# A change to a kernel

A Trainium2 kernel in raw Bass. Each change is traced through the code before it is run; then its result is given, and at the end why.

## The inputs

From the reference program:

~~~python
D_MODEL = 1024
BATCH = 1
SEQ = 512
DEPTH = 1
NORM_EPS = 1e-6
N_MOD = 6
RW_HEADS = 8
RW_HEAD_DIM = 64
RW_WIDTH = RW_HEADS * RW_HEAD_DIM
RW_DECAY_LORA = 64
RW_AAA_LORA = 64
RW_GATE_LORA = 128
RW_GN_EPS = 64e-5
RW_COLS = 3 * RW_WIDTH + RW_DECAY_LORA + RW_AAA_LORA + RW_GATE_LORA
NSA_HEADS = 8
NSA_KV_GROUPS = 2
NSA_HPG = NSA_HEADS // NSA_KV_GROUPS
NSA_HEAD_DIM = 64
NSA_WIDTH = NSA_HEADS * NSA_HEAD_DIM
NSA_KV_WIDTH = NSA_KV_GROUPS * NSA_HEAD_DIM
NSA_N_BRANCH = 3
NSA_COLS = NSA_WIDTH + 6 * NSA_KV_WIDTH + NSA_N_BRANCH * NSA_HEADS
CMP_LEN = 32
CMP_STRIDE = 16
CMP_RATIO = CMP_LEN // CMP_STRIDE
CMP_HIDDEN = 256
SEL_BLK = 64
SEL_RATIO = SEL_BLK // CMP_STRIDE
SEL_TOPN = 16
WINDOW = 512
Q_BLK = 128
ROPE_THETA = 10000.0
MASK_NEG = -1e30
SEL_FORCE = 1e9
N_BRANCHES = 2
MERGE_COLS = N_BRANCHES * D_MODEL
IN_COLS = RW_COLS + NSA_COLS + MERGE_COLS
N_EXPERT_GROUPS = 4
EXPERTS_PER_GROUP = 8
N_EXPERTS = N_EXPERT_GROUPS * EXPERTS_PER_GROUP
~~~

The reference program's inputs, by name, type and shape:

~~~text
x: float32 [1, 512, 1024]
c: float32 [1, 1024]
w_ada: float32 [1, 1024, 6144]
b_ada: float32 [1, 6144]
norm_mix_g: float32 [1, 1024]
w_in: float32 [1, 1024, 5144]
rwkv_mu: float32 [1, 1792]
rwkv_w0: float32 [1, 512]
rwkv_w2: float32 [1, 64, 512]
rwkv_a0: float32 [1, 512]
rwkv_a2: float32 [1, 64, 512]
rwkv_g2: float32 [1, 128, 512]
rwkv_kk: float32 [1, 512]
rwkv_ka: float32 [1, 512]
rwkv_rk: float32 [1, 8, 64]
rwkv_ln_w: float32 [1, 512]
rwkv_ln_b: float32 [1, 512]
cmp_pe_k: float32 [1, 32, 64]
cmp_w1_k: float32 [1, 2048, 256]
cmp_w2_k: float32 [1, 256, 64]
cmp_pe_v: float32 [1, 32, 64]
cmp_w1_v: float32 [1, 2048, 256]
cmp_w2_v: float32 [1, 256, 64]
p_rwkv: float32 [1, 512, 1024]
p_nsa: float32 [1, 512, 1024]
w_out: float32 [1, 1024, 1024]
norm_ffn_g: float32 [1, 1024]
w_router_grp: float32 [1, 1024, 4]
b_router_grp: float32 [1, 4]
w_router_exp: float32 [1, 1024, 32]
b_router_exp: float32 [1, 32]
moe_w_gate: float32 [1, 32, 1024, 512]
moe_w_up: float32 [1, 32, 1024, 512]
moe_w_down: float32 [1, 32, 512, 1024]
norm_final_g: float32 [1024]
~~~

## The kernel

This version passes the check below. Parts that the changes do not touch are left out, as marked.

~~~python
from contextlib import ExitStack
import numpy as np
import concourse.bass as bass
from concourse import mybir
P = 128
D = 1024
T = 512
NT = T // P
KD = D // P
RW = 512
HEADS = 8
HD = 64
# ... lines 13 to 17 left out
IN_COLS = GATE0 + 2 * D
# ... lines 19 to 22 left out
EH = 512
HALF = P // 2
NPAIR = E // 2
OVER = 2 * T // HALF - 1
NBLK = NPAIR + OVER
# ... lines 28 to 35 stand in the diff
I32 = mybir.dt.int32
U32 = mybir.dt.uint32
ALU = mybir.AluOpType
ACT = mybir.ActivationFunctionType
AX = mybir.AxisListType.X
def constants():
    f = np.float32
    i = np.arange(P)
    parts = {}
    parts["ident"] = np.eye(P)
    parts["incl"] = (i[:, None] <= i[None, :])
    parts["strict"] = (i[:, None] < i[None, :])
    half_of = np.arange(HD)
    for n in range(6):
        m = 1 << n
        same = (i[:, None] % HD // (2 * m)) == (half_of[None, :] // (2 * m))
        parts[f"lvl{n}"] = same & (i[:, None] % (2 * m) < m) & (half_of[None, :] % (2 * m) >= m)
    parts["lvlid"] = i[:, None] % HD == half_of[None, :]
    head_of = np.arange(RW) // HD
    parts["headsums"] = (head_of.reshape(CT, P).T[:, :, None] == np.arange(HEADS)).reshape(P, CT * HEADS)
    parts["headspread"] = (i[:, None] == head_of[None, :])
    parts["headsel"] = (i[:, None] // HD == np.arange(2)[None, :])
    parts["causal"] = np.where(i[None, :] <= i[:, None], 0.0, NEG)
    parts["ones"] = np.ones((P, P))
# ... lines 60 to 66 left out
    parts["ccos"] = np.tile(cos[end].T, (4, 1)) * f(0.5)
    parts["csin"] = np.concatenate([-sin[end].T, sin[end].T] * 2) * f(0.5)
    seen = np.concatenate([end, [T]])[None, :] <= np.arange(T)[:, None]
    parts["cmask"] = tile(np.where(seen, 0.0, NEG))
    parts["cseen"] = tile(seen.any(1, keepdims=True).astype(f))
    parts["expert"] = np.broadcast_to(np.arange(E), (P, E))
    parts["expert_down"] = np.broadcast_to(E - np.arange(E), (P, E))
    parts["group_down"] = np.broadcast_to(NG - np.arange(NG), (P, NG))
    parts["group_down_of"] = np.broadcast_to(NG - np.arange(E) // EG, (P, E))
    parts["iota"] = np.broadcast_to(i, (P, P))
    parts["place"] = i[:, None]
    parts["tile_of"] = np.broadcast_to(np.tile(np.arange(NT), 2), (P, 2 * NT))
    late = lambda k: 2 if k == "headspread" else 1 if k.startswith("lvl") else 0
    at, cols, n, common = {}, [], 0, 0
    for k in sorted(parts, key=late):
        at[k] = (n, n + parts[k].shape[1])
        n += parts[k].shape[1]
        common = common if late(k) else n
        cols.append(parts[k].astype(f))
    return np.concatenate(cols, 1), at, common
def stream_units(A):
    ada = A["w_ada"][0].rearrange("(p k) n -> p k n", k=KD)
    win = A["w_in"][0].rearrange("(p k) n -> p k n", k=KD)
    units = []
    def ada_unit(u):
        units.append((f"ada{u}", [(0, P, (KD, 512), ada[:, :, 512 * u:512 * u + 512])]))
# ... lines 93 to 100 stand in the diff
    ada_unit(5)
    win_unit("zr3", 1536, 256)
    ada_unit(6)
    win_unit("q", NSA0, 512)
    ada_unit(7)
    win_unit("kcvc", NSA0 + 512, 256)
    ada_unit(8)
    win_unit("kv", NSA0 + 768, 512)
    for u in (9, 10, 11):
        ada_unit(u)
    for j in range(2):
        for b in range(2):
            win_unit(f"zg{b}{j}", GATE0 + D * b + 512 * j, 512)
    for name in ("k", "v"):
        units.append((f"w1{name}", [(0, P, (16, 256), A[f"cmp_w1_{name}"][0].rearrange("(l q) f -> q l f", q=P))]))
    units.append(("p_rwkv", [(0, P, (4, D), A["p_rwkv"][0].rearrange("(j p) n -> p j n", j=4))]))
    p_nsa = A["p_nsa"][0].rearrange("(g j d) n -> g d j n", g=2, j=4)
    units.append(("p_nsa", [(HD * g, HD, (4, D), p_nsa[g]) for g in range(2)]))
    wo = A["w_out"][0].rearrange("(p k) n -> p k n", k=KD)
    for h in range(2):
        units.append((f"wo{h}", [(0, P, (4, D), wo[:, 4 * h:4 * h + 4, :])]))
    return units
def build(nc, A, out):
    consts_np, at, NC = constants()
    units = stream_units(A)
    index = {name: n for n, (name, _) in enumerate(units)}
    NU = len(units)
# ... lines 128 to 134 stand in the diff
    fills[R2 - 1] += 1
    fills[0] += 1
    with ExitStack() as top:
        stage_sems = []
        def sem(name):
            stage_sems.append(nc.alloc_semaphore(name))
            return stage_sems[-1]
# ... lines 142 to 151 left out
        cst = sb("cst", [P, NC])
        ones_bf = sb("ones_bf", [P, P], BF16)
        strict_bf = sb("strict_bf", [P, P], BF16)
        mod = sb("mod", [P, 6, D])
        ps = top.enter_context(nc.psum_tensor("ps", [P, 8, 512], F32))
        gates_dram = nc.dram_tensor("gates_dram", [2, T, D], F32).ap()
        u2_dram = nc.dram_tensor("u2_dram", [T, D], F32).ap()
        y_dram = nc.dram_tensor("y_dram", [NBLK * P, D], F32).ap()
        def C(name):
            a, b = at[name]
            return cst[:, a:b]
# ... lines 163 to 168 stand in the diff
            return ring_slot(where[index[name]])[:, 0:k * n].rearrange("p (k n) -> p k n", k=k)
        def need(eng, name):
            n = index[name]
            eng.wait_ge(unit_in[where[n]], arrived[n])
        def give_back(eng, name):
            eng.sem_inc(unit_free[where[index[name]]], 1)
        def load_units(eng, first, last):
# ... lines 176 to 184 stand in the diff
        class Chain:
            def __init__(self, eng, s):
                self.eng, self.s, self.n = eng, s, 0
            def __call__(self, ins):
# ... lines 189 to 191 left out
        def norm_mod(ctx, tag, src, u, uT, g_row, junk, shift, scale, keep_rows):
            s_sq, s_sc, s_rt, s_u, s_uT, s_ev, s_row = (sem(f"{tag}_{x}") for x in
# ... lines 194 to 199 left out
            def square(eng, i):
                if i:
                    eng.wait_ge(s_sq, i)
                eng.activation(junk, src[:, i, :], ACT.Square, accum_out=ss[:, i:i + 1]).then_inc(s_sq, 1)
            def mean(eng, a, b):
                eng.wait_ge(s_sq, b)
                eng.tensor_scalar(ms[:, a:b], ss[:, a:b], 1.0 / D, 1e-6, ALU.mult, ALU.add).then_inc(s_sc, b - a)
# ... lines 207 to 231 left out
            def evacuate(eng, i):
                for b in range(2):
                    eng.wait_ge(s_uT, 2 * i + b + 1)
                    eng.activation(uT[:, 4 * b:4 * b + 4, P * i:P * i + P],
                                   ps[:, (2 * i + b) % 4, :].rearrange("p (k t) -> p k t", k=4),
                                   ACT.Copy).then_inc(s_ev, 1)
# ... lines 238 to 263 left out
        early = alloc(attn, "early", [P, 2 * NT * (P + 1) + 2 * T])
# ... lines 265 to 268 left out
        csil = alloc(stage1, "csil", [P, KD])
# ... lines 270 to 276 left out
        acc = alloc(stage1, "acc", [P, 2, 512])
# ... lines 278 to 291 left out
        hx, h1, h2, h3 = (acc[:, 0, P * n:P * n + 4 * NCMP] for n in range(4))
        hidk = acc[:, 1, 0:4 * NCMP].rearrange("p (t g n) -> p t g n", t=2, g=2)
        hidv = vrep[:, :].rearrange("p (t g j n) -> p t g j n", t=2, g=2, j=4)
        kr = [acc[:, 1, P + 32 * n:P + 32 * n + NCMP] for n in range(2)]
# ... lines 296 to 307 left out
        s_c, s_h, s_small = sem("s_c"), sem("s_h"), sem("s_small")
        s_csig, s_dve, s_bf, s_par, s_parT = sem("s_csig"), sem("s_dve"), sem("s_bf"), sem("s_par"), sem("s_parT")
        s_acc, s_modp, s_mod, s_zp, s_ze, s_zbz, s_shift = (sem(f"s_{x}") for x in
            "acc modp mod zp ze zbz shift".split())
        c_ld, c_pe, c_kc, c_blk, c_g1, c_th, c_h, c_kT, c_dve, c_v0 = (
            sem(f"c_{n}") for n in "ld pe kc blk g1 th h kT dve v0".split())
        s_gd = [sem(f"s_gd{n}") for n in range(2)]
        (w_ld, w_th, w_kk, w_sq, w_ss, w_lp, w_e, w_rk, w_use, w_b, w_A, w_rn, w_pool, w_job,
# ... lines 316 to 321 stand in the diff
        ztiles += [("q", "q", i, 0) for i in range(NT)]
        ztiles += [("T", "kcvc", ZT_TILES + t, P * t) for t in range(2)]
        ztiles += [("kv", "kv", i, 0) for i in range(NT)]
        ztiles += [("gl", None, i, 0) for i in range(NT)]
        zg0 = len(ztiles)
        ztiles += [("zg", f"zg{b}{j}", i, 0) for j in range(2) for b in range(2) for i in range(NT)]
        last_of = {u: n for n, (_, u, _, _) in enumerate(ztiles) if u}
        ada_at, u = [], 4
        for _, name, _, _ in ztiles:
            ada_at.append([])
            while u < 12 and index[f"ada{u}"] < (index[name] if name else NU) + RP - 1:
                ada_at[-1].append(u)
# ... lines 334 to 339 left out
        job_at = {(kind, c): k for k, (_, kind, c) in enumerate(jobs)}
        by_act = [sum(kind in "HVWAU" for _, kind, _ in jobs[:k + 1]) for k in range(len(jobs))]
        by_dve = [sum(kind in "SBPKC" for _, kind, _ in jobs[:k + 1]) for k in range(len(jobs))]
        def jobs_after(n, kinds):
            return [(k, kind, c) for k, (at_, kind, c) in enumerate(jobs) if at_ == n and kind in kinds]
        def side(k):
            return ps[:, 6 + k % 2, :]
        scan_at, outs_at, exp_at = ({a: c for c, a in enumerate(t)} for t in
                                    ((18, 20, 22, 28), (19, 21, 23, 29), (18, 20, 22, 28)))
        with nc.Block() as block:
            @block.sync
# ... lines 351 to 360 stand in the diff
                for parity in range(2):
                    for g in range(2):
                        sp.dma_start(kc2[HD * parity:HD * parity + HD, :, g, 0:T - parity],
                                     kcvc[HD * g:HD * g + HD, :, parity:T]).then_inc(c_kc, 16)
                load_units(sp, index["w1k"], index["w1v"] + 1)
# ... lines 366 to 368 left out
            def _(pool):
                link = Chain(pool, w_pool)
                pool.dma_start(gcol[:, :], A["norm_mix_g"][0].rearrange("(p k) -> p k", k=KD)).then_inc(s_small, 16)
                pool.dma_start(bcol[:, :, :], A["b_ada"][0, 0:2 * D].rearrange("(s p k) -> p s k", s=2, k=KD))\
# ... lines 373 to 375 left out
                row = 0
                for name in ("rwkv_mu", "rwkv_w0", "rwkv_a0", "rwkv_kk", "rwkv_ka"):
                    v = A[name].rearrange("a (t p) -> (a t) p", p=P)
                    pool.dma_start(parr[row:row + v.shape[0], :], v).then_inc(s_par, 16)
# ... lines 380 to 388 stand in the diff
                pool.dma_start(lora[0:HD, :], A["rwkv_w2"][0]).then_inc(w_ld, 16)
                pool.dma_start(lora[HD:P, :], A["rwkv_a2"][0]).then_inc(w_ld, 16)
                for n, name in enumerate(("k", "v")):
                    pool.dma_start(pe_rows[:, n, :], A[f"cmp_pe_{name}"][0].rearrange("(l q) d -> l (q d)", q=2))\
# ... lines 393 to 413 left out
                for i in range(NT):
                    pool.wait_ge(s_ze, 21 + i)
                    for b in range(2):
                        k = kv[:, i, 256 * b:256 * b + 128].rearrange("p (h d) -> p h d", d=32)
                        kh = kv[:, i, 256 * b:256 * b + 128].rearrange("p (g c d) -> p g c d", c=2, d=32)
                        t, s_ = (rope_k[:, x_, :].rearrange("p (h d) -> p h d", d=32) for x_ in range(2))
# ... lines 420 to 423 left out
                        link(pool.tensor_tensor(s_, k, sin, ALU.mult))
# ... lines 425 to 429 left out
                for n in range(2):
                    for half in range(2):
                        for g in range(2):
                            src = kc2[:, n, g, :].rearrange("p (m r x) -> p r m x", r=8, x=2)
                            link(pool.tensor_tensor(blk[n][:, 8 * half:8 * half + 8, g, :],
                                                    src[:, :, half:half + NCMP, 0],
                                                    peT[:, n, 8 * half:8 * half + 8].unsqueeze(2)
                                                    .to_broadcast([P, 8, NCMP]), ALU.add))
                    pool.sem_inc(c_blk, 1)
                pool.wait_ge(c_ld, 96)
            @block.scalar
            def _(act):
                act.wait_ge(s_c, 32)
                act.activation(csig[:, :], crow[:, :], ACT.Sigmoid).then_inc(s_csig, 1)
                act.wait_ge(s_h, 16)
                for i in range(NT):
                    if i:
                        act.wait_ge(x_sq, i)
# ... lines 448 to 453 stand in the diff
                    act.wait_ge(x_T, n + 1)
                    act.activation(uT[:, 4 * b:4 * b + 4, P * i:P * i + P],
                                   ps[:, n % 4, :].rearrange("p (k t) -> p k t", k=4), ACT.Copy).then_inc(x_ev, 1)
                act.wait_ge(s_parT, 1)
                act.activation(par[:, :], ps[:, 6, 0:34], ACT.Copy).then_inc(s_mod, 1)
                nshift = 0
                for n, (kind, _, i, _) in enumerate(ztiles):
                    act.wait_ge(s_zp, n + 1)
                    src = ps[:, n % 4, :]
# ... lines 463 to 471 left out
                    elif kind == "gl":
                        dst, src = glog[:, i, :], ps[:, n % 4, 0:24]
# ... lines 474 to 482 left out
                    act.activation(dst, src, ACT.Sigmoid if kind == "zg" else ACT.Copy).then_inc(s_ze, 1)
# ... lines 484 to 503 left out
                    for k, kind, c in jobs_after(n, "HVWA"):
# ... lines 505 to 507 left out
                        elif kind == "V":
                            act.activation(vt[:, :, P * c:P * c + P], side(k).rearrange("p (i d) -> p i d", i=NT),
                                           ACT.Copy).then_inc(w_jobA, 1)
# ... lines 511 to 519 left out
                    if n in exp_at:
# ... lines 521 to 526 left out
                        act.activation(ee[:, :], logp[:, :], ACT.Exp, scale=DK).then_inc(w_e, 1)
                        lp = chunks(logp[:, :])
                        act.activation(chunks(ei[:, :]), lp[:, :, 1:], ACT.Exp, scale=-DK).then_inc(w_e, 1)
                        act.activation(e0s[:, c % 2, :], lp[:, :, 0], ACT.Exp, scale=-DK).then_inc(w_e, 1)
                    for u in ada_later[n]:
                        act.wait_ge(s_modp, u + 1)
                        act.activation(mod[:, u // 2, 512 * (u % 2):512 * (u % 2) + 512], ps[:, 4 + u % 2, :],
                                       ACT.Copy).then_inc(s_mod, 1)
                for n in range(2):
                    act.wait_ge(c_g1, n + 1)
                    act.activation(h2, h1, ACT.Tanh, scale=float(np.sqrt(2 / np.pi))).then_inc(c_th, 1)
            @block.vector
            def _(dve):
# ... lines 540 to 545 stand in the diff
                    a = acc[:, u % 2, :]
# ... lines 547 to 565 stand in the diff
                dve.wait_ge(s_small, 48)
                dve.wait_ge(s_modp, 4)
                link(dve.tensor_tensor(scol[:, :, :], ps[:, 4, 0:2 * KD].rearrange("p (s k) -> p s k", s=2), bcol[:, :, :],
                                       ALU.add))
                link(dve.scalar_tensor_tensor(scol[:, 1, :], scol[:, 1, :], 1.0, gcol[:, :], ALU.add, ALU.mult))
                dve.sem_inc(s_mod, 4)
                dve.wait_ge(x_ev, 2 * NT)
# ... lines 573 to 577 left out
                def scan_and_key(c):
                    dve.wait_ge(w_jobA, by_act[job_at["W", c]])
                    for i in range(NT):
                        link(dve.tensor_tensor_scan(wtab[:, P * i:P * i + P], C("ones"),
# ... lines 582 to 588 left out
                    dve.sem_inc(w_lp, 1)
# ... lines 590 to 608 left out
                def compressed_hidden(k, c):
                    pp = side(k)[:, 0:4 * NCMP]
                    if c == 0:
                        dve.wait_ge(s_modp, 12)
# ... lines 613 to 616 left out
                    dve.sem_inc(w_jobD, 1)
# ... lines 618 to 638 left out
                for n in range(len(ztiles) + 1):
                    kind, name, i, _ = ztiles[n] if n < len(ztiles) else ("end", None, 0, 0)
# ... lines 641 to 651 left out
                    if n == 10:
                        dve.wait_ge(w_jobA, by_act[job_at["H", 0]])
                        link(dve.tensor_scalar(norms[:, :], norms[:, :], 1e-12, None, ALU.max))
                        dve.reciprocal(norms[:, :], norms[:, :]).then_inc(w_rn, 1)
                    for k, what, c in jobs_after(n - 1, "SBPKC"):
                        dve.wait_ge(w_job, k + 1)
                        if what == "P":
# ... lines 659 to 661 left out
                            dve.sem_inc(c_pe, 1)
# ... lines 663 to 675 left out
                    for u in ada_at[n] if n < len(ztiles) else ():
                        ada(u)
                    if zg0 + 4 <= n < zg0 + 4 + NT:
# ... lines 679 to 682 left out
                        t, s_ = (v.rearrange("p (h d) -> p h d", d=32) for v in (zd[:, 0:512], wtab[:, :]))
# ... lines 684 to 687 left out
                        link(dve.tensor_tensor(s_, x_, sin, ALU.mult))
# ... lines 689 to 691 left out
            def _(pe):
                pe.wait_ge(s_const, 16)
                pe.wait_ge(s_c, 32)
                def spread_mod(u):
                    pe.wait_ge(s_acc, u + 1)
                    pe.wait_ge(s_mod, max(u, 5))
# ... lines 698 to 721 stand in the diff
                            pe.wait_ge(w_jobD, by_dve[k - 2])
                        else:
                            pe.wait_ge(w_jobA, by_act[k - 2])
                    if kind == "S":
                        pe.wait_ge(w_rn, 1)
                        ins = pe.matmul(side(k), spread[:, P * c:P * c + P], norms[:, :], start=True, stop=True)
                    elif kind == "V":
                        pe.wait_ge(s_shift, 9 + c)
                        for i in range(NT):
                            ins = pe.transpose(side(k)[:, P * i:P * i + P], vT[:, c, P * i:P * i + P], C("ident"))
# ... lines 732 to 735 left out
                    elif kind == "P":
                        pe.wait_ge(c_ld, 96)
                        for n_ in range(2):
                            ins = pe.transpose(side(k)[:, 16 * n_:16 * n_ + 16], pe_rows[:, n_, :], C("ident")[0:16, 0:16])
                    elif kind == "K":
                        w1 = "w1" + "kv"[c]
                        need(pe, w1)
                        pe.wait_ge(c_blk, c + 1)
                        for t in range(2):
                            for l in range(16):
                                ins = pe.matmul(side(k)[:, 2 * NCMP * t:2 * NCMP * (t + 1)],
                                                slot(w1, 16, 256)[:, l, P * t:P * t + P],
# ... lines 748 to 762 left out
                                                start=(t == 0), stop=(t == 1))
                    else:
                        pe.wait_ge(w_rk, c + 1)
                        for i in range(NT):
# ... lines 767 to 798 stand in the diff
                                            start=(k == 0), stop=(k == KD - 1))
                        elif kind == "gl":
                            ins = pe.matmul(ps[:, n % 4, 0:24], uT[:, k, P * i:P * i + P], wgl[:, k, :],
                                            start=(k == 0), stop=(k == KD - 1))
                        else:
                            w = slot(name, KD, 512)[:, k, :]
# ... lines 805 to 808 left out
                    if name and last_of[name] == n:
                        pe.wait_ge(s_zp, n + 1)
                        give_back(pe, name)
                    for u in ada_later[n]:
                        spread_mod(u)
                    if 6 <= n < 6 + CT:
# ... lines 815 to 821 left out
                        if c == CT - 1:
                            pe.wait_ge(w_ss, CT)
                            pe.sem_inc(w_job, 1)
# ... lines 825 to 844 left out
        (a_bf, a_qT, a_q, a_kT, a_k, a_sc, a_dve, a_cad, a_csub, a_cex, a_cp, a_cT, a_cTe, a_S, a_mx, a_ex, a_rc, a_scl, a_TR,
         a_evD, a_evA, a_PV, a_o, a_oe) = (
            sem(f"a_{n}") for n in ("bf qT q kT k sc dve cad csub cex cp cT cTe S mx ex rc scl TR "
# ... lines 848 to 850 left out
        GI = NI // CT
# ... lines 852 to 854 left out
        with nc.Block() as block:
            @block.sync
            def _(sp):
                load_units(sp, index["w1v"] + 1, index["wo0"])
            @block.gpsimd
            def _(pool):
                for t in range(NI):
                    j, i, _ = items[t]
# ... lines 863 to 870 left out
            def _(dve):
                link = Chain(dve, a_dve)
                dve.tensor_copy(causal_bf[:, :], C("causal")).then_inc(a_bf, 1)
                dve.tensor_copy(ident_bf[:, :], C("ident")).then_inc(a_bf, 1)
# ... lines 875 to 884 left out
                def compressed(step):
                    for g in range(2):
                        if step == 0:
# ... lines 888 to 891 left out
                            dve.sem_inc(a_cad, 1)
# ... lines 893 to 906 left out
                for t in range(NI + LAG):
# ... lines 908 to 913 left out
                    if 1 <= t <= NI:
                        dve.wait_ge(a_ex, t)
                        dve.reciprocal(rsum[:, (t - 1) % 4, :], rsum[:, (t - 1) % 4, :]).then_inc(a_rc, 1)
# ... lines 917 to 925 left out
            def _(act):
                for i in range(NT):
                    act.wait_ge(a_qT, i + 1)
                    act.activation(qT[:, :, P * i:P * i + P], ps[:, i, :].rearrange("p (j t) -> p j t", j=CT),
                                   ACT.Copy, scale=HD ** -0.5).then_inc(a_q, 1)
                for t in range(NI + LAG + 2):
# ... lines 932 to 945 left out
                    if 0 <= e < NI and e % 2 == 1:
# ... lines 947 to 949 left out
                        act.activation(probT[e % 2][:, :, 0:rows_of(e)], ps[:, 4:6, 0:rows_of(e)], ACT.Copy).then_inc(a_evA, 1)
                    if t == 7:
                        act.wait_ge(a_cT, 1)
                        act.activation(pcT[:, :, :], ps[:, 4:6, :], ACT.Copy).then_inc(a_cTe, 1)
                    o = (t - LAG - 1) // GI - 1
                    if o >= 0 and (t - LAG - 1) % GI == 0:
                        act.wait_ge(a_o, o + 1)
                        act.activation(ynT[:, o, :], ps[:, 6 + o % 2, :], ACT.Copy).then_inc(a_oe, 1)
            @block.tensor
            def _(pe):
                ident = C("ident")
# ... lines 961 to 1001 left out
                def weighted(t):
                    j, i, b = items[t]
                    evicted(t)
                    first, last = t % GI == 0, t % GI == GI - 1
# ... lines 1006 to 1053 left out
        q_ld, q_z, q_yc, q_sq, q_v, q_s, q_yb, q_done = (sem(f"q_{n}") for n in "ld z yc sq v s yb done".split())
# ... lines 1055 to 1110 left out
        g_gr, g_ge, g_ldA, g_ldP, g_xf0, g_xt0, g_x0, g_x0e, g_lm, g_t1, g_t1e, g_x, g_xe, g_xt, g_xte = (
            sem(f"g_{n}") for n in "gr ge ldA ldP xf0 xt0 x0 x0e lm t1 t1e x xe xt xte".split())
        g_t2, g_t2e, g_x2, g_x2e = (sem(f"g_{n}") for n in "t2 t2e x2 x2e".split())
        g_kb, g_kbe, g_w, g_we, g_u, g_ue, g_y, g_ye, g_s, g_se, g_dve, g_pool = (
            sem(f"g_{n}") for n in "kb kbe w we u ue y ye s se dve pool".split())
# ... lines 1116 to 1131 left out
        with nc.Block() as block:
            @block.sync
            def _(sp):
# ... lines 1135 to 1139 left out
            def _(pool):
                link = Chain(pool, g_pool)
                link(pool.memset(zeros[:, :], 0.0))
                pool.dma_start(y_dram[NPAIR * P:, :].rearrange("(b p) d -> p b d", p=P),
                               zeros[:, :].unsqueeze(1).to_broadcast([P, OVER, D])).then_inc(q_z, 16)
# ... lines 1145 to 1173 left out
            def _(dve):
# ... lines 1175 to 1200 left out
                def w_out(c):
# ... lines 1202 to 1205 left out
                    dve.sem_inc(g_we, 1)
                def state_out(c):
# ... lines 1208 to 1217 left out
                    dve.sem_inc(g_se, 1)
# ... lines 1219 to 1258 left out
            def _(act):
                def lower(c):
# ... lines 1261 to 1264 left out
                    act.activation(ld[c % 2][r, :, :, :], gb[c % 2][r, :, :, 1, 0:HD], ACT.Copy).then_inc(g_ldA, 1)
                lower(0)
                lower(1)
                for k in range(2):
                    for q_ in range(2):
                        act.wait_ge(g_x0, 2 * k + q_ + 1)
                        act.activation(xm[q_][:, :, :, :], wide8(2 + q_), ACT.Copy).then_inc(g_x0e, 1)
                    for n in range(1, NLV + 1):
                        for q_ in range(2):
                            act.wait_ge(g_x, nth(k, q_, n))
                            act.activation(xm[q_][:, :, :, :], wide8(2 + q_), ACT.Copy).then_inc(g_xe, 1)
                            act.wait_ge(g_xt, nth(k, q_, n))
                            if n < NLV:
                                act.activation(xt[q_][:, :, :, :], wide8(4 + q_), ACT.Copy).then_inc(g_xte, 1)
# ... lines 1279 to 1291 left out
                    for c in (2 * k, 2 * k + 1):
                        for m in range(2):
                            act.wait_ge(g_kb, 2 * c + m + 1)
                            act.activation(kb[:, m, :], ps[:, 6 + m, :], ACT.Copy).then_inc(g_kbe, 1)
                        act.wait_ge(g_u, c + 1)
                        act.activation(usb, ps[:, 2, :].rearrange("p (h d) -> p h d", h=HEADS), ACT.Copy).then_inc(g_ue, 1)
# ... lines 1298 to 1310 left out
            def _(pe):
                ident = C("ident")
                ar = zrT[:, :, :].rearrange("p t (c n) -> p t c n", c=NT)
                def gram(c, of, m, banks):
                    for j in range(2):
                        ct = 2 * m + j
                        for p_ in range(2):
                            r = halves[p_]
                            src = bt[r, ct, P * c:P * c + P] if of == "b" else zrT[r, 4 + ct, P * c:P * c + P]
# ... lines 1320 to 1391 left out
                def recur(c):
# ... lines 1393 to 1400 left out
                    for m in range(2):
                        for ct in range(CT):
                            src = (zrT[:, 4 + ct, P * c:P * c + P], bt[:, ct, P * c:P * c + P])[m]
# ... lines 1404 to 1449 left out
        q_g, q_fin, q_dve, q_pool = (sem(f"q_{n}") for n in "g fin dve pool".split())
        with nc.Block() as block:
            @block.gpsimd
            def _(pool):
                norm_bonus(pool, Chain(pool, q_pool), NT - 1)
            @block.scalar
            def _(act):
# ... lines 1457 to 1459 left out
            def _(dve):
# ... lines 1461 to 1475 left out
            def _(pe):
# ... lines 1477 to 1505 left out
        (m_yT, m_yTe, m_p, m_mg, m_mT, m_mTe, m_o, m_h, m_dve, m_h0, m_g, m_wr, m_lg) = (
            sem(f"m_{n}") for n in "yT yTe p mg mT mTe o h dve h0 g wr lg".split())
        m_gt = [sem(f"m_gt{n}") for n in range(2)]
# ... lines 1509 to 1540 left out
        r_a, r_b, r_e, r_oh, r_rk, r_dve, r_at, r_tab, r_sl, r_ov, r_row = (
            sem(f"r_{n}") for n in "a b e oh rk dve at tab sl ov row".split())
# ... lines 1543 to 1547 left out
        x_in = [sem(f"x_in{q_}") for q_ in range(2)]
        y_st = [sem(f"y_st{q_}") for q_ in range(2)]
        e_idx, e_xT, e_xe, e_g, e_sl, e_u, e_hd, e_hT, e_he, e_d, e_y = (
            sem(f"e_{n}") for n in "idx xT xe g sl u hd hT he d y".split())
        v_ld, v_idx, v_x, v_xT, v_xe, v_g, v_sl, v_hd, v_hT, v_he, v_d, v_y, v_st, v_seen = (
            sem(f"v_{n}") for n in "ld idx x xT xe g sl hd hT he d y st seen".split())
# ... lines 1554 to 1568 left out
        def load_expert(eng, kind, b):
            for half in range(2):
                s_, turns = place_of(kind, b, half)
# ... lines 1572 to 1579 left out
                else:
                    eng.wait_ge(unit_free[s_], turns + fills[s_])
                e_ = 2 * b + half
                src = dn[e_] if kind == "d" else gu["gu".index(kind)][e_]
                eng.dma_start(expert_slot(s_, 4 if kind == "d" else KD), src).then_inc(unit_in[s_], 16)
        def need_expert(eng, kind, b):
            out = []
            for half in range(2):
                s_, turns = place_of(kind, b, half)
                eng.wait_ge(unit_in[s_], 16 * turns + (total[s_] + 16))
                out.append(expert_slot(s_, 4 if kind == "d" else KD))
            return out
        def expert_done(eng, kind, b):
            for half in range(2):
                eng.sem_inc(unit_free[place_of(kind, b, half)[0]], 1)
        def wait(eng, s_, v):
            if v > 0:
                eng.wait_ge(s_, v)
# ... lines 1598 to 1605 left out
        f_in = [sem(f"f_in{n}") for n in range(2 * NT)]
        f_ld, f_eps, f_h, f_sq, f_rt, f_o, f_out, f_dve = (sem(f"f_{n}") for n in "ld eps h sq rt o out dve".split())
        out_t = out[0].rearrange("(i p) d -> i p d", p=P)
        with nc.Block() as block:
            @block.sync
            def _(sp):
# ... lines 1612 to 1632 left out
                def first():
                    sp.wait_ge(e_d, 2 * NPAIR)
                def body(v):
# ... lines 1636 to 1640 left out
                    sp.sem_inc(v_seen, 1)
# ... lines 1642 to 1650 left out
            def _(pool):
# ... lines 1652 to 1676 left out
                def first():
                    pool.wait_ge(e_xT, NPAIR)
                def body(v):
                    pool.tensor_copy(idx[:, 0:1], slots[:, bass.ds(v + NPAIR, 1)]).then_inc(v_idx, 1)
                    pool.wait_ge(v_idx, v + 1)
                    pool.sem_inc(v_seen, 1)
# ... lines 1683 to 1687 left out
                    pool.sem_inc(v_seen, 1)
# ... lines 1689 to 1699 left out
            def _(act):
# ... lines 1701 to 1725 left out
                def finish(b):
                    act.wait_ge(e_hT, b + 1)
                    wait(act, e_d, 2 * b)
                    act.activation(hdT, ps[:, 6, :].rearrange("p (j t) -> p j t", j=4), ACT.Copy).then_inc(e_he, 1)
# ... lines 1730 to 1734 left out
                def first():
# ... lines 1736 to 1751 left out
            def _(dve):
# ... lines 1753 to 1764 left out
                dve.sem_inc(unit_free[R2 - 1], 1)
# ... lines 1766 to 1824 left out
                link(dve.tensor_tensor_scan(ovi[:, :], C("ones")[:, 0:E], nov[:, :], 0.0, ALU.mult, ALU.add))
# ... lines 1826 to 1895 left out
                def first():
# ... lines 1897 to 1929 left out
            def _(pe):
                ident = C("ident")
                for n in range(NT):
                    src = yr(n)
# ... lines 1934 to 1937 left out
                def turned(m):
                    for b in range(2):
# ... lines 1940 to 1943 left out
                        src = mg[:, m, :].rearrange("t (p k) -> t k p", k=KD)
# ... lines 1945 to 1964 left out
                pe.sem_inc(unit_free[0], 1)
# ... lines 1966 to 2013 left out
                def tokens(b):
                    pe.wait_ge(x_in[b % 2], 16 * (b // 2) + 16)
                    wait(pe, e_xe, b)
                    src = xg[:, b % 2, :].rearrange("t (p k) -> t k p", k=KD)
# ... lines 2018 to 2033 left out
                def hidden(b):
                    pe.wait_ge(e_hd, b + 1)
                    wait(pe, e_he, b)
                    src = hd.rearrange("t (p j) -> t j p", j=4)
# ... lines 2038 to 2063 left out
                def first():
                    pe.wait_ge(e_y, 2 * NPAIR)
                    pe.wait_ge(e_xe, NPAIR)
                def body(v):
                    pe.wait_ge(v_x, 16 * v + 16)
                    src = xg[:, 0, :].rearrange("t (p k) -> t k p", k=KD)
# ... lines 2070 to 2080 left out
                    src = hd.rearrange("t (p j) -> t j p", j=4)
# ... lines 2082 to 2095 left out
def kernel(**inputs):
# ... lines 2097 to 2102 left out
    for name in _INS:
        a = _np.ascontiguousarray(inputs[name])
        arrays[f"in_{name}_dram"] = a
        aps[name] = nc.dram_tensor(f"in_{name}_dram", a.shape, _mybir.dt.from_np(a.dtype), kind="ExternalInput").ap()
    table = constants()[0]
    arrays["consts_dram"] = table
    aps["consts"] = nc.dram_tensor("consts_dram", table.shape, _mybir.dt.float32, kind="ExternalInput").ap()
# ... lines 2110 to 2113 left out
~~~

## The check

Each version is built for the chip and then run in the instruction-level simulator with its race detector on. The run must end, and the outputs must be finite and agree with the reference within bounds. A version can fail by a data race, a semaphore race, a deadlock, NaN or inf, wrong values, a read of memory that it has not written, or a refusal by the build. The simulator fills memory that was never written with NaN and refuses most reads of bytes that still belong to an earlier tile.

## Change 1, to the kernel above

~~~diff
--- before.py
+++ after.py
@@ -28,8 +28,8 @@
 R = 9
 R2 = 6
 RP = 3
+FRONT = 5
 SLOT = 4096
-PE_ROWS = 3
 NEG = -1e30
 F32 = mybir.dt.float32
 BF16 = mybir.dt.bfloat16
@@ -93,8 +93,8 @@
     def win_unit(name, c0, n):
         units.append((name, [(0, P, (KD, n), win[:, :, c0:c0 + n])]))
     for u in range(4):
-        ada_unit(u)
-    win_unit("zr0", 0, 512)
+        units.append((f"ada{u}", [(0, P, (1, 2 * D), ada[:, 2 * u + h:2 * u + h + 1, 0:2 * D]) for h in range(2)]))
+    units.append(("zr0", [(0, P, (4, 512), win[:, 4 * h:4 * h + 4, 0:512]) for h in range(2)]))
     win_unit("zr1", 512, 512)
     ada_unit(4)
     win_unit("zr2", 1024, 512)
@@ -128,7 +128,7 @@
     where = [n % RP for n in range(NU - 2)] + [RP, RP + 1]
     total, arrived, fills, turn_of = [0] * R, [], [0] * R, []
     for n, (_, parts) in enumerate(units):
-        total[where[n]] += 16 * len(parts)
+        total[where[n]] += 16 * len(parts) if n >= FRONT else 0
         arrived.append(total[where[n]])
         turn_of.append(fills[where[n]])
         fills[where[n]] += 1
@@ -163,6 +163,7 @@
         unit_in = [nc.alloc_semaphore(f"unit_in{s}") for s in range(R)]
         unit_free = [nc.alloc_semaphore(f"unit_free{s}") for s in range(R)]
         s_const = sem("s_const")
+        s_part = [sem(f"s_part{n}") for n in range(2 * FRONT)]
         def ring_slot(s_):
             return ring[:, s_, :] if s_ < RP else more[0][:, s_ - RP, :] if s_ < R2 else more[s_ - R2 + 1]
         def slot(name, k, n):
@@ -176,9 +177,13 @@
             for n in range(first, last):
                 if turn_of[n]:
                     eng.wait_ge(unit_free[where[n]], turn_of[n])
-                for p0, np_, (k, w), src in units[n][1]:
-                    eng.dma_start(ring_slot(where[n])[p0:p0 + np_, 0:k * w].rearrange("p (k n) -> p k n", k=k), src)\
-                       .then_inc(unit_in[where[n]], 16)
+                at_ = 0
+                for m, (p0, np_, (k, w), src) in enumerate(units[n][1]):
+                    landed = s_part[2 * n + m] if n < FRONT else unit_in[where[n]]
+                    eng.dma_start(ring_slot(where[n])[p0:p0 + np_, at_:at_ + k * w].rearrange("p (k n) -> p k n", k=k), src)\
+                       .then_inc(landed, 16)
+                    if n < FRONT:
+                        at_ += k * w
         def warm(pe, n=8):
             for _ in range(n):
                 pe.matmul(ps[:, 7, :], C("ident"), cst[:, 0:T], start=True, stop=True)
@@ -316,6 +321,8 @@
          w_jobA, w_jobD) = (
             sem(f"w_{n}") for n in "ld th kk sq ss lp e rk use b A rn pool job jobA jobD".split())
         junk1 = ps[:, 6:8, :].rearrange("p b n -> p (b n)")
+        s_ak, s_pk, s_csil = sem("s_ak"), sem("s_pk"), sem("s_csil")
+        acc1 = early[:, 0:2 * D]
         x_sq, x_ms, x_rt, x_rs, x_sc, x_T, x_ev, s_u1 = (sem(f"x_{n}") for n in "sq ms rt rs sc T ev u1".split())
         xss, xms, xrt, xrs = (n1s[:, n, :] for n in range(4))
         ztiles = [("T", f"zr{t // 4}", t, P * (t % 4)) for t in range(ZT_TILES)]
@@ -351,10 +358,9 @@
             def _(sp):
                 sp.dma_start(crow[:, :], A["c"][0].rearrange("(p k) -> p k", k=KD)).then_inc(s_c, 16)
                 sp.dma_start(bada[:, :], A["b_ada"].rearrange("a (u n) -> (a u) n", n=512)).then_inc(s_c, 16)
-                load_units(sp, 0, 1)
+                sp.dma_start(cst[:, :], A["consts"][:, 0:NC]).then_inc(s_const, 16)
                 sp.dma_start(x, A["x"][0].rearrange("(i p) d -> p i d", p=P)).then_inc(s_h, 16)
-                sp.dma_start(cst[:, :], A["consts"][:, 0:NC]).then_inc(s_const, 16)
-                load_units(sp, 1, index["w1k"])
+                load_units(sp, 0, index["w1k"])
                 sp.wait_ge(w_use, CT)
                 sp.wait_ge(w_b, CT)
                 sp.wait_ge(s_ze, 20)
@@ -380,9 +386,6 @@
                     row += v.shape[0]
                 pool.dma_start(parr[row:row + CT, :], A["rwkv_rk"][0].rearrange("(t h) d -> t (h d)", h=2))\
                     .then_inc(s_par, 16)
-                pool.wait_ge(x_rs, 1)
-                for i in range(NT):
-                    pool.tensor_scalar(x[:, i, :], x[:, i, :], xrs[:, i:i + 1], None, ALU.mult).then_inc(x_sc, 1)
                 pool.wait_ge(x_ev, 2 * NT)
                 pool.dma_start(late[:, :], A["consts"][:, NC:NC + NL]).then_inc(w_ld, 16)
                 pool.dma_start(spread[:, :], A["consts"][0:HEADS, NC + NL:NC + NL + RW]).then_inc(w_ld, 16)
@@ -448,6 +451,9 @@
                     act.activation(junk1, x[:, i, :], ACT.Square, accum_out=xss[:, i:i + 1]).then_inc(x_sq, 1)
                 act.wait_ge(x_ms, 1)
                 act.activation(xrt, xms, ACT.Sqrt).then_inc(x_rt, 1)
+                act.wait_ge(x_rs, 1)
+                for i in range(NT):
+                    act.activation(x[:, i, :], x[:, i, :], ACT.Copy, scale=xrs[:, i:i + 1]).then_inc(x_sc, 1)
                 act.wait_ge(s_const, 16)
                 for n in range(2 * NT):
                     i, b = n // 2, n % 2
@@ -540,6 +546,7 @@
                 link = Chain(dve, s_dve)
                 dve.wait_ge(s_csig, 1)
                 link(dve.tensor_tensor(csil[:, :], crow[:, :], csig[:, :], ALU.mult))
+                dve.sem_inc(s_csil, 1)
                 def ada(u):
                     need(dve, f"ada{u}")
                     w = slot(f"ada{u}", KD, 512)
@@ -547,19 +554,27 @@
                     if u >= 2:
                         dve.wait_ge(s_modp, u - 1)
                     link(dve.tensor_scalar(a, w[:, 0, :], csil[:, 0:1], None, ALU.mult))
-                    for k in range(1, KD - PE_ROWS if u == 3 else KD):
+                    for k in range(1, KD):
                         link(dve.scalar_tensor_tensor(a, w[:, k, :], csil[:, k:k + 1], a, ALU.mult, ALU.add))
-                        if u == 1 and k == 3:
-                            dve.wait_ge(x_rt, 1)
-                            dve.reciprocal(xrs, xrt).then_inc(x_rs, 1)
-                    if u != 3:
-                        give_back(dve, f"ada{u}")
+                    give_back(dve, f"ada{u}")
                     dve.sem_inc(s_acc, 1)
-                ada(0)
-                dve.wait_ge(x_sq, NT)
-                dve.tensor_scalar(xms, xss, 1.0 / D, 1e-6, ALU.mult, ALU.add).then_inc(x_ms, 1)
-                for u in range(1, 4):
-                    ada(u)
+                for k in range(KD):
+                    dve.wait_ge(s_part[k], 16)
+                    w = slot(f"ada{k // 2}", 2, 2 * D)[:, k % 2, :]
+                    if k == 0:
+                        dve.tensor_scalar(acc1[:, :], w, csil[:, 0:1], None, ALU.mult).then_inc(s_ak, 1)
+                    else:
+                        n = D if k % 2 else 2 * D
+                        dve.wait_ge(s_ak, k)
+                        dve.scalar_tensor_tensor(acc1[:, 0:n], w[:, 0:n], csil[:, k:k + 1], acc1[:, 0:n], ALU.mult, ALU.add)\
+                            .then_inc(s_ak, 1)
+                    if k == 1:
+                        dve.wait_ge(x_sq, NT)
+                        dve.tensor_scalar(xms, xss, 1.0 / D, 1e-6, ALU.mult, ALU.add).then_inc(x_ms, 1)
+                        dve.wait_ge(x_rt, 1)
+                        dve.reciprocal(xrs, xrt).then_inc(x_rs, 1)
+                dve.wait_ge(s_ak, KD)
+                dve.sem_inc(s_acc, 4)
                 dve.wait_ge(s_const, 16)
                 dve.tensor_copy(ones_bf[:, :], C("ones")).then_inc(s_bf, 1)
                 dve.tensor_copy(strict_bf[:, :], C("strict")).then_inc(s_bf, 1)
@@ -698,24 +713,38 @@
                     pe.matmul(ps[:, 4 + u % 2, :], C("ones"), acc[:, u % 2, :], start=True, stop=False)
                     pe.matmul(ps[:, 4 + u % 2, :], C("ident")[0:12, u:u + 1].to_broadcast([12, P]), bada[:, :],
                               start=False, stop=True).then_inc(s_modp, 1)
-                def column_mod(u):
+                def column(u, k, lhs, rhs, first, last):
                     r = slice(HD * (u % 2), HD * (u % 2) + HD)
-                    def column(k, lhs, rhs, first, last):
-                        return pe.matmul(ps[r, 4, KD * (u // 2) + k:KD * (u // 2) + k + 1], lhs, rhs,
-                                         start=(first and u < 2 and k == 0), stop=(last and u >= 2 and k == KD - 1))
-                    if u == 3:
-                        need(pe, "ada3")
-                        w = slot("ada3", KD, 512)
-                        for kk in range(KD - PE_ROWS, KD):
-                            for k in range(KD):
-                                column(k, w[:, kk, k::KD], csil[:, kk:kk + 1], False, False)
-                    pe.wait_ge(s_acc, u + 1)
+                    return pe.matmul(ps[r, 4, KD * (u // 2) + k:KD * (u // 2) + k + 1], lhs, rhs, start=first, stop=last)
+                def column_rows(u):
+                    pe.wait_ge(s_part[2 * u + 1], 16)
+                    w = slot(f"ada{u}", 2, 2 * D)[:, 1, :]
                     for k in range(KD):
-                        ins = column(k, acc[:, u % 2, k::KD], C("ones")[:, 0:1], True, True)
-                    ins.then_inc(s_modp, 1)
-                    if u == 3:
-                        pe.wait_ge(s_modp, 4)
-                        give_back(pe, "ada3")
+                        for h in range(2):
+                            ins = column(2 + h, k, w[:, D + 512 * h + k:D + 512 * h + 512:KD], csil[:, 2 * u + 1:2 * u + 2],
+                                         u == 0 and k == 0, False)
+                    ins.then_inc(s_pk, 1)
+                def ada_back(u):
+                    pe.wait_ge(s_pk, u + 1)
+                    pe.wait_ge(s_ak, 2 * u + 2)
+                    give_back(pe, f"ada{u}")
+                def column_sums(s_):
+                    pe.wait_ge(s_ak, KD - s_)
+                    for k in range(KD):
+                        for h in range(2):
+                            ins = column(2 * s_ + h, k, acc1[:, D * s_ + 512 * h + k:D * s_ + 512 * h + 512:KD],
+                                         C("ones")[:, 0:1], False, s_ == 0 and k == KD - 1)
+                    ins.then_inc(s_modp, 2)
+                def x_turned(i):
+                    pe.wait_ge(x_sc, i + 1)
+                    xv = x[:, i, :].rearrange("t (p k) -> t k p", k=KD)
+                    for b in range(2):
+                        n = 2 * i + b
+                        if n >= 4:
+                            pe.wait_ge(x_ev, n - 3)
+                        for k in range(4):
+                            ins = pe.transpose(ps[:, n % 4, P * k:P * k + P], xv[:, 4 * b + k, :], C("ident"))
+                        ins.then_inc(x_T, 1)
                 def side_job(k, kind, c):
                     if k >= 2:
                         if jobs[k - 2][1] in "SBPKC":
@@ -767,32 +796,39 @@
                             ins = pe.matmul(side(k)[:, 2 * i:2 * i + 2], tmp[:, c % 2, P * i:P * i + P], C("headsel"),
                                             start=True, stop=True)
                     ins.then_inc(w_job, 1)
-                column_mod(0)
+                for _ in range(6):
+                    pe.matmul(ps[:, 5, :], C("ident"), cst[:, 0:T], start=True, stop=True)
+                pe.wait_ge(s_csil, 1)
+                column_rows(0)
+                ada_back(0)
                 pe.wait_ge(s_par, 96)
                 pe.wait_ge(x_sq, NT)
                 pe.transpose(ps[:, 6, 0:34], parr[:, :], C("ident")[0:34, 0:34]).then_inc(s_parT, 1)
-                for n in range(2 * NT):
-                    i, b = n // 2, n % 2
-                    pe.wait_ge(x_sc, i + 1)
-                    if n >= 4:
-                        pe.wait_ge(x_ev, n - 3)
-                    xv = x[:, i, :].rearrange("t (p k) -> t k p", k=KD)
-                    for k in range(4):
-                        ins = pe.transpose(ps[:, n % 4, P * k:P * k + P], xv[:, 4 * b + k, :], C("ident"))
-                    ins.then_inc(x_T, 1)
-                for u in range(1, 4):
-                    column_mod(u)
+                x_turned(0)
+                x_turned(1)
+                column_rows(1)
+                ada_back(1)
+                x_turned(2)
+                x_turned(3)
+                column_rows(2)
+                ada_back(2)
+                column_sums(1)
+                column_rows(3)
+                column_sums(0)
+                ada_back(3)
                 pe.wait_ge(x_ev, 2 * NT)
                 pe.wait_ge(s_small, 48)
                 pe.wait_ge(s_mod, 5)
                 for n, (kind, name, i, c0) in enumerate(ztiles):
-                    if name:
+                    if name and name != "zr0":
                         need(pe, name)
                     if n >= 4:
                         pe.wait_ge(s_ze, n - 3)
                     for k in range(KD):
                         if n == 0:
                             pe.wait_ge(s_u1, k + 1)
+                            if k % 4 == 0:
+                                pe.wait_ge(s_part[2 * index["zr0"] + k // 4], 16)
                         if kind == "T":
                             w = 256 if name in ("zr3", "kcvc") else 512
                             ins = pe.matmul(ps[:, n % 4, :], slot(name, KD, w)[:, k, c0:c0 + P], uT[:, k, :],
~~~

### Trace

1. The diff in order.
   - Constants: `FRONT = 5` enters, `PE_ROWS` goes.
   - Units: ada0-3 become two-row units of 2048 columns; zr0 becomes two parts.
   - Accounting: `total` skips n < 5.
   - Semaphores: ten `s_part`, plus `s_ak`, `s_pk`, `s_csil`.
   - `load_units`: column offset `at_` and a choice of semaphore.
   - `acc1` is `early[:, 0:2*D]`.
   - SP: consts and x now precede the units.
   - Pool loses the scaling of x; ACT gains it.
   - DVE: a row-wise accumulation replaces `ada(0..3)`.
   - PE: `column_rows`, `ada_back`, `column_sums`, `x_turned`, six matmuls into bank 5, and a new zr0 wait.

2. Layout of the front units. For u=0, parts h=0,1 read `ada[:, 0:1, 0:2048]` and `ada[:, 1:2, 0:2048]`, and land at columns 0 and 2048 of the 4096-element slot. `slot("ada0", 2, 2*D)` reads those two rows. For u=3 they are rows 6 and 7. zr0 has 4x512 = 2048 per part, so `slot("zr0", KD, 512)` sees k=0..3 then k=4..7. For n >= 5, `at_` stays 0, so p_nsa's two partition halves both start at column 0.

3. Ring counts. Slots for n=0..6 are 0,1,2,0,1,2,0, and turns are 0,0,0,1,1,1,2. Is `unit_in` still consistent? The increments use `s_part` exactly when n < 5, and `total` skips the same units. zr1 then has arrived=16 on slot 2 and ada4 arrived=16 on slot 0, one DMA each. The expert formulas take `total[s_]`, so they shift equally. Each `s_part[2n+m]` receives one DMA of 16, for indices 0..9, so no wait can be met by a mixture of DMAs.

4. Reuse of slots. ada3 waits `unit_free[0] >= 1`. `ada_back(0)` gives that after `s_pk >= 1` (PE's reads of row 1) and `s_ak >= 2` (DVE k=0,1). zr0 in slot 1 waits for `ada_back(1)`: s_pk 2, s_ak 4. zr1 in slot 2 waits for `ada_back(2)`: s_pk 3, s_ak 6. ada4 waits for count 2 on slot 0, given by `ada_back(3)` at s_pk 4, s_ak 8. All readers of each old occupant are covered.

5. Arithmetic on DVE. k=0 writes 2048 columns of `acc1`. k=1 waits s_ak 1 and adds only 0:1024. k=2 waits s_ak 2 and adds all 2048. k=7 adds 0:1024. The second half lacks rows 1,3,5,7, which `column_rows(0..3)` supplies with `csil[:, 2*u+1:2*u+2]`. For h=0,k=0, w columns D:D+512:8 are 64 columns, out to partitions 0..63 of bank 4 column 8; h=1 goes to partitions 64..127. Partition p column k stands for 8p+k, matching the `(p k)` layout of `bcol`. No row is missed or doubled.

6. Is PE reading `acc1` while DVE writes it? `column_sums(1)` waits s_ak 7, so k=6 is complete, and it reads 1024:2048. The only write outstanding is k=7 over 0:1024, disjoint. `column_sums(0)` waits s_ak 8. DVE's own dependent steps wait s_ak k each trip, as the Trainium skill's VectorE page requires for same-engine read-after-write.

7. PSUM bits. `start` is true in `column_rows(0)`, k=0, for h=0 and h=1: quadrants 0-1 and then 2-3 of bank 4. The Trainium skill's PSUM page says this clears the bank on those quadrants only. Columns 9..15 then find clear bits and overwrite; rows 1..3 accumulate. Columns 0..7 are first written by `column_sums(0)` without start, also on clear bits. Does a later start erase a sum? The six added matmuls hit bank 5 and precede it all; transposes use banks 0-3 and 6. DVE reads bank 4 only after s_modp 4, that is 2+2 with the second on PE's last column matmul. `spread_mod(4)` restarts bank 4 after s_mod 5, which needs DVE's +4 following that read.

8. Bank 5 operands: `cst[:, 0:T]` and ident are behind PE's `s_const` wait. The next writer of bank 5 is PE in `spread_mod(5)`, in matmul order, and ACT reads it only after that.

9. x scaling. ACT's squares finish before `x_ms` (DVE waits x_sq 4), and `x_rs` follows the reciprocal, so the in-place Copy has ordered inputs. A [P,1] pointer scale is an ACTIVATE operand by the ScalarE page. PE waits x_sc i+1. Pool's removed wait `x_rs` is implied by its next wait, x_ev 8, since that needs every transpose. Bank 6's transpose keeps its x_sq 4 wait against `junk1`.

10. Possible cycle. DVE at k=1 needs only ACT squares and `x_rt`. ACT then scales and awaits x_T. PE reaches `x_turned(0)` after `ada_back(0)`, whose s_ak 2 is issued before DVE's x_sq wait. Banks 0-3 are reused for n=4..7 behind x_ev 1..4, which ACT gives in order. s_ak 7 needs ada3, whose load needs only step 4's first return. `column_rows(3)` needs s_part[7], likewise. No cycle.

11. csil: the link, then `s_csil`, and PE waits for it. The Chain body is partly left out, but give-backs already follow links in this form. DVE's bulk s_acc +4 follows s_ak 8; `ada(4)` waits s_modp 3 and raises s_acc to 5, which `spread_mod(4)` expects.

12. zr0: at n=0, k=0 waits s_part[8] and k=4 waits s_part[9]. Tiles n=1..3 skip `need` but follow on the same engine. Its give-back is unchanged.

13. Space and aliasing of `early`: 2*4*129+1024 = 2056 columns, and `acc1` takes 2048. The call form without a dtype is the one `acc` uses. k=0 writes all 2048 before any read. Could another engine fill `early` in stage 1 before s_ak 8, for instance a memset on Pool? Its views and several Pool and ACT lines are left out. The printed lines show no such writer, and one that depends on the z tiles would come after s_modp 4.

14. Forecast. Flags, counts, slot returns and PSUM starts all close. The riskiest new access is the `early` scratch against hidden early writers; its visible overlap with PE closes at `pe.wait_ge(s_ak, KD - s_)`. A pass is expected, with a data race over `early` as the residual possibility.

Verdict before the run: it passes the check (chance of passing: 80 in 100).

### Result

The version passed the check. It also gave the right result on a Trainium2 chip.

## Why change 1 passed

A near version failed with a data race:

~~~text
RaceCondition: Single-core race (core 0)
READ(early) without proper synchronization with prior op WRITE(early) which is DVE instruction #11, but this READ is only synchronized with DVE instructions through #10.
Prior Instruction I-572 : DVE TensorScalarPtr wait:S[s_ak]>=7 out=[dt.float32@early_set:[[2056, 128], [1, 1024]]] in=[dt.float32@ring_set+2048:[[12288, 128], [1, 1024]], dt.float32@csil_set+7:[[8, 128], [1, 1]], dt.float32@early_set:[[2056, 128], [1, 1024]]] op0=AluOpType.mult reverse0=False op1=AluOpType.add reverse1=False apply_transpose=False is_tensor_scalar_addr=False is_scalar_tensor_tensor=True is_tensor_tensor_scan=False negate_second_output=False  update:S[s_ak]++1
[cut]
~~~

From that version to this one:

~~~diff
--- before.py
+++ after.py
@@ -574,4 +574,5 @@
                         dve.wait_ge(x_rt, 1)
                         dve.reciprocal(xrs, xrt).then_inc(x_rs, 1)
+                dve.wait_ge(s_ak, KD)
                 dve.sem_inc(s_acc, 4)
                 dve.wait_ge(s_const, 16)
@@ -728,12 +729,11 @@
                     pe.wait_ge(s_ak, 2 * u + 2)
                     give_back(pe, f"ada{u}")
-                def column_sums():
-                    pe.wait_ge(s_acc, 4)
-                    for s_ in range(2):
-                        for k in range(KD):
-                            for h in range(2):
-                                ins = column(2 * s_ + h, k, acc1[:, D * s_ + 512 * h + k:D * s_ + 512 * h + 512:KD],
-                                             C("ones")[:, 0:1], False, s_ == 1 and k == KD - 1)
-                        ins.then_inc(s_modp, 2)
+                def column_sums(s_):
+                    pe.wait_ge(s_ak, KD - s_)
+                    for k in range(KD):
+                        for h in range(2):
+                            ins = column(2 * s_ + h, k, acc1[:, D * s_ + 512 * h + k:D * s_ + 512 * h + 512:KD],
+                                         C("ones")[:, 0:1], False, s_ == 0 and k == KD - 1)
+                    ins.then_inc(s_modp, 2)
                 def x_turned(i):
                     pe.wait_ge(x_sc, i + 1)
@@ -813,6 +813,7 @@
                 column_rows(2)
                 ada_back(2)
+                column_sums(1)
                 column_rows(3)
-                column_sums()
+                column_sums(0)
                 ada_back(3)
                 pe.wait_ge(x_ev, 2 * NT)
~~~

The easiest place to break is the hand-over of `acc1` from DVE to PE. The last DVE step, k=7, rewrites `acc1[:, 0:1024]`, and `column_sums(0)` reads exactly those columns. `pe.wait_ge(s_ak, KD - s_)` makes PE wait for 8, and the eighth increment is attached to the k=7 instruction itself. `column_sums(1)` waits for 7, when k=6 is complete, and reads columns 1024 to 2047, which k=7 does not touch.

The near version waited for `s_acc` 4, raised by a bare `dve.sem_inc(s_acc, 4)` with nothing before it that waited for k=7. The PSUM page of the Trainium skill gives the rule: a sequencer-only increment can fire while earlier engine instructions are still in flight.

The message fits: I-572 waits for `s_ak` 7, uses `csil` column 7 and writes 1024 columns of `early`, so it is k=7. Its own wait orders k=6, hence "only synchronized with DVE instructions through #10". The reader is not named; it is likely a `column_sums` matmul over the first 1024 columns.

The added `dve.wait_ge(s_ak, KD)` also makes `s_acc` follow completion.

The trace in hindsight. Step 6 decided it, by pairing each `column_sums` wait with the columns that k=7 still writes. Recounted: turns 0,0,0,1,1,1,2; `early` has 2·4·129 + 1024 = 2056 columns, of which `acc1` takes 2048; `s_modp` reaches 2 + 2 = 4.

Step 11 mentions `s_acc` rising after `s_ak` 8 without saying that only the wait before the bare increment makes it so. In this version no printed reader of `acc1` relies on `s_acc`, since `column_sums` waits on `s_ak`. Steps 11 and 13 rest on left-out lines: the body of `Chain`, and the other views and users of `early`. The simulator's pass settles both doubts for its race detector; the chip's correct result adds that no harm showed there.

To carry over. When an accumulation is handed to another engine, check that the reader's count comes from an increment attached to the last writing instruction or to a later compute instruction or drain of the same engine, or that a bare `sem_inc` follows a wait for that instruction or an explicit drain; for an earlier count, check that the columns still being written are disjoint from those read and, in PSUM, that they lie in another bank or quadrant.
